# Gated hybrid RG-LRU and attention layer: PSUM bank reassignment around the Q projections and statistics, F32R RMS reductions, split Q tiles, and a reordered embedding and gate tail

A Trainium2 kernel in Tile, reviewed for correctness before it was run.

## The reference

~~~python
import jax, jax.numpy as jnp
from jax import lax
import numpy as np
D_MODEL = 1024
BATCH = 1
SEQ = 512
DEPTH = 1
D_RNN = D_MODEL
RNN_BLOCKS = 16
RNN_BLOCK_W = D_RNN // RNN_BLOCKS
CONV_W = 4
LRU_C = 8.0
HEAD_DIM = 64
N_Q_HEADS = D_MODEL // HEAD_DIM
N_KV_HEADS = 4
GQA_GROUP = N_Q_HEADS // N_KV_HEADS
WINDOW = 128
ATTN_BLOCK = WINDOW
ROPE_THETA = 10000.0
Q_W = N_Q_HEADS * HEAD_DIM
KV_W = N_KV_HEADS * HEAD_DIM
D_FF = 4 * D_MODEL
PLE_DIM = 256
NORM_EPS = 1e-6
IN_WIDTHS = [D_RNN, D_RNN, Q_W, KV_W, KV_W, D_MODEL, D_MODEL]
IN_TOTAL = int(sum(IN_WIDTHS))
SPLIT_IDX = [int(v) for v in np.cumsum(IN_WIDTHS)[:-1]]
kernel_name = 'hybrid_rglru_swa_sink_gated_block'
def _rmsnorm(t, g):
    tf = t.astype(jnp.float32)
    y = tf * lax.rsqrt(jnp.mean(tf * tf, axis=-1, keepdims=True) + NORM_EPS)
    return (y * g.astype(jnp.float32)).astype(t.dtype)
def _rope_tables(S):
    inv = ROPE_THETA ** (-jnp.arange(0, HEAD_DIM, 2, dtype=jnp.float32) / HEAD_DIM)
    ang = jnp.arange(S, dtype=jnp.float32)[:, None] * inv[None, :]
    return jnp.cos(ang), jnp.sin(ang)
def _rope(t, cos, sin):
    tf = t.astype(jnp.float32)
    t1, t2 = jnp.split(tf, 2, axis=-1)
    c = cos[None, :, None, :]
    s = sin[None, :, None, :]
    return jnp.concatenate([t1 * c - t2 * s, t2 * c + t1 * s], axis=-1).astype(t.dtype)
def _causal_conv(t, w, b):
    S = t.shape[1]
    tp = jnp.pad(t, ((0, 0), (CONV_W - 1, 0), (0, 0)))
    out = b + tp[:, 0:S] * w[0]
    for j in range(1, CONV_W):
        out = out + tp[:, j:j + S] * w[j]
    return out
def _rg_lru(xc, w_rg, b_rg, w_ig, b_ig, lam):
    B, S, _ = xc.shape
    xb = xc.reshape(B, S, RNN_BLOCKS, RNN_BLOCK_W)
    r = jax.nn.sigmoid(jnp.einsum('bshi,hij->bshj', xb, w_rg).reshape(B, S, D_RNN) + b_rg)
    i = jax.nn.sigmoid(jnp.einsum('bshi,hij->bshj', xb, w_ig).reshape(B, S, D_RNN) + b_ig)
    log_a = -LRU_C * r.astype(jnp.float32) * jax.nn.softplus(-lam.astype(jnp.float32))
    a = jnp.exp(log_a)
    mult = jnp.sqrt(-jnp.expm1(2.0 * log_a))
    bterm = mult * (i * xc).astype(jnp.float32)
    def combine(left, right):
        a1, b1 = left
        a2, b2 = right
        return a1 * a2, a2 * b1 + b2
    _, h = lax.associative_scan(combine, (a, bterm), axis=1)
    return h.astype(xc.dtype)
def _sliding_window_attention(q, k, v, q_gain, k_gain, sinks, cos, sin):
    B, S, _ = q.shape
    NB = S // ATTN_BLOCK
    q = _rope(_rmsnorm(q.reshape(B, S, N_Q_HEADS, HEAD_DIM), q_gain), cos, sin)
    k = _rope(_rmsnorm(k.reshape(B, S, N_KV_HEADS, HEAD_DIM), k_gain), cos, sin)
    v = v.reshape(B, S, N_KV_HEADS, HEAD_DIM)
    qb = q.reshape(B, NB, ATTN_BLOCK, N_KV_HEADS, GQA_GROUP, HEAD_DIM)
    def band(t):
        tb = t.reshape(B, NB, ATTN_BLOCK, N_KV_HEADS, HEAD_DIM)
        prev = jnp.pad(tb[:, :-1], ((0, 0), (1, 0), (0, 0), (0, 0), (0, 0)))
        return jnp.concatenate([prev, tb], axis=2)
    kb = band(k)
    vb = band(v)
    s = jnp.einsum('bnqkgd,bnckd->bnkgqc', qb, kb).astype(jnp.float32) * (HEAD_DIM ** -0.5)
    qi = jnp.arange(ATTN_BLOCK)[:, None]
    ci = jnp.arange(2 * ATTN_BLOCK)[None, :]
    diff = ATTN_BLOCK + qi - ci
    blk = jnp.arange(NB)[:, None, None]
    valid = (diff >= 0) & (diff < WINDOW) & ((blk - 1) * ATTN_BLOCK + ci >= 0)
    s = jnp.where(valid[None, :, None, None, :, :], s, -jnp.inf)
    sink = sinks.astype(jnp.float32).reshape(N_KV_HEADS, GQA_GROUP)[None, None, :, :, None, None]
    m = jnp.maximum(jnp.max(s, axis=-1, keepdims=True), sink)
    e = jnp.exp(s - m)
    probs = e / (jnp.sum(e, axis=-1, keepdims=True) + jnp.exp(sink - m))
    o = jnp.einsum('bnkgqc,bnckd->bnqkgd', probs.astype(v.dtype), vb)
    return o.reshape(B, S, Q_W)
def setup_inputs(seed: int = 0) -> dict:
    key = jax.random.key(seed)
    ks = jax.random.split(key, 24)
    f32 = jnp.float32
    L = DEPTH
    def nrm(k, shape, scale):
        return jax.random.normal(k, shape, f32) * scale
    u = jax.random.uniform(ks[10], (L, D_RNN), f32, minval=0.9, maxval=0.999)
    s_a = u ** (1.0 / LRU_C)
    lru_lambda = jnp.log(s_a) - jnp.log1p(-s_a)
    return {
        'x': nrm(ks[0], (BATCH, SEQ, D_MODEL), 1.0),
        'p': nrm(ks[1], (DEPTH, BATCH, SEQ, PLE_DIM), 1.0),
        'g_mix': 1.0 + nrm(ks[2], (L, D_MODEL), 0.02),
        'w_in': nrm(ks[3], (L, D_MODEL, IN_TOTAL), D_MODEL ** -0.5),
        'conv_w': nrm(ks[4], (L, CONV_W, D_RNN), CONV_W ** -0.5),
        'conv_b': nrm(ks[5], (L, D_RNN), 0.01),
        'w_rg': nrm(ks[6], (L, RNN_BLOCKS, RNN_BLOCK_W, RNN_BLOCK_W), RNN_BLOCK_W ** -0.5),
        'b_rg': nrm(ks[7], (L, D_RNN), 0.01),
        'w_ig': nrm(ks[8], (L, RNN_BLOCKS, RNN_BLOCK_W, RNN_BLOCK_W), RNN_BLOCK_W ** -0.5),
        'b_ig': nrm(ks[9], (L, D_RNN), 0.01),
        'lru_lambda': lru_lambda,
        'w_rnn_proj': nrm(ks[11], (L, D_RNN, D_MODEL), D_RNN ** -0.5),
        'q_gain': 1.0 + nrm(ks[12], (L, HEAD_DIM), 0.02),
        'k_gain': 1.0 + nrm(ks[13], (L, HEAD_DIM), 0.02),
        'sinks': nrm(ks[14], (L, N_Q_HEADS), 0.5),
        'w_attn_proj': nrm(ks[15], (L, Q_W, D_MODEL), Q_W ** -0.5),
        'w_out': nrm(ks[16], (L, D_MODEL, D_MODEL), D_MODEL ** -0.5),
        'g_mlp': 1.0 + nrm(ks[17], (L, D_MODEL), 0.02),
        'w_up': nrm(ks[18], (L, D_MODEL, D_FF), D_MODEL ** -0.5),
        'w_down': nrm(ks[19], (L, D_FF, D_MODEL), D_FF ** -0.5),
        'g_ple': 1.0 + nrm(ks[20], (L, D_MODEL), 0.02),
        'w_ple_gate': nrm(ks[21], (L, D_MODEL, D_MODEL), D_MODEL ** -0.5),
        'w_ple_proj': nrm(ks[22], (L, PLE_DIM, D_MODEL), PLE_DIM ** -0.5),
    }
def reference(x, p, g_mix, w_in, conv_w, conv_b, w_rg, b_rg, w_ig, b_ig, lru_lambda,
              w_rnn_proj, q_gain, k_gain, sinks, w_attn_proj, w_out, g_mlp, w_up, w_down,
              g_ple, w_ple_gate, w_ple_proj):
    S = x.shape[1]
    cos, sin = _rope_tables(S)
    for l in range(DEPTH):
        h = _rmsnorm(x, g_mix[l])
        z = h @ w_in[l]
        x_rnn, g_rnn, q, k, v, gate_a, gate_b = jnp.split(z, SPLIT_IDX, axis=-1)
        xc = _causal_conv(x_rnn, conv_w[l], conv_b[l])
        hr = _rg_lru(xc, w_rg[l], b_rg[l], w_ig[l], b_ig[l], lru_lambda[l])
        y_a = (hr * jax.nn.gelu(g_rnn)) @ w_rnn_proj[l]
        y_b = _sliding_window_attention(q, k, v, q_gain[l], k_gain[l], sinks[l], cos, sin) @ w_attn_proj[l]
        merged = jax.nn.sigmoid(gate_a) * y_a + jax.nn.sigmoid(gate_b) * y_b
        x = x + merged @ w_out[l]
        hm = _rmsnorm(x, g_mlp[l])
        x = x + jnp.square(jax.nn.relu(hm @ w_up[l])) @ w_down[l]
        e = p[l] @ w_ple_proj[l]
        x = x + e * jax.nn.sigmoid(_rmsnorm(x, g_ple[l]) @ w_ple_gate[l])
    return x
_drawn_inputs = setup_inputs
def setup_inputs(seed=0):
    import zlib
    import numpy as np
    out = dict(_drawn_inputs(seed))
    spreads = {}
    factors = {'g_mix': 7.687,
     'conv_b': 9.256,
     'b_rg': 57.987,
     'b_ig': 51.896,
     'q_gain': 8.0,
     'k_gain': 8.0,
     'sinks': 64.0,
     'g_mlp': 17.072,
     'g_ple': 200.0,
     'w_ple_gate': 29.144,
     'p': 8.0,
     'w_ple_proj': 8.0}
    for name, (base, spread) in spreads.items():
        noise = np.random.default_rng([zlib.crc32(name.encode()), seed]).standard_normal(out[name].shape)
        drawn = base * np.exp(spread * noise) if base else spread * noise
        out[name] = __import__('jax').numpy.asarray(drawn.astype(out[name].dtype))
    for name, factor in factors.items():
        out[name] = (out[name] * factor).astype(out[name].dtype)
    return out
~~~

## The kernel before

This version passed the check below.

~~~python
from contextlib import ExitStack
from functools import partial
import concourse.bass as bass
import concourse.tile as tile
from concourse import mybir
from concourse.masks import make_identity
from concourse._compat import with_exitstack
F32 = mybir.dt.float32
F32R = mybir.dt.float32r
AF = mybir.ActivationFunctionType
ALU = mybir.AluOpType
AX = mybir.AxisListType
PSUM = bass.MemoryType.PSUM
P = 128
S = 512
D = 1024
KC = D // P
HD = 64
NB = S // P
EPS = 1e-6
NEG = -3.0e38
U_QKV = 0
U_X = 12
U_GATE = 20
U_GB = 21
U_GA = 29
U_ATT = 37
U_G = 45
U_RNN = 53
U_OUT = 61
U_MLP = 69
U_PLE = 133
U_PG = 135
N_UNITS = 143
V_GMIX, V_GMLP, V_GPLE, V_CB, V_BRG, V_BIG, V_LAM, V_CW = 0, 8, 16, 24, 32, 40, 48, 56
N_VEC = 56 + 4 * 8
AHEAD = 3
F_BUFS = 24
W_BUFS = 4
N_WARM = 8
CUT = 4
LAG = 2
def weight_order():
    def run(u, n=KC):
        return list(range(u, u + n))
    o = run(U_QKV, 12) + run(U_GB) + run(U_GA)
    for m in range(KC + LAG):
        if m < KC:
            o.append(U_X + m)
        if m >= LAG:
            o.append(U_ATT + m - LAG)
    o += run(U_G) + run(U_RNN) + run(U_OUT) + run(U_MLP, 64) + run(U_PLE, 2) + run(U_PG)
    assert sorted(o + run(U_GATE, 1)) == list(range(N_UNITS))
    return o
@with_exitstack
def layer_kernel(ctx, tc, w_all, x_t, p_t, vecs, row, ctab, out_t):
    nc = tc.nc
    const = ctx.enter_context(tc.tile_pool(name="const", bufs=1))
    wp = ctx.enter_context(tc.tile_pool(name="wp", bufs=2))
    act = ctx.enter_context(tc.tile_pool(name="act", bufs=1))
    ps = ctx.enter_context(tc.tile_pool(name="ps", bufs=1, space=PSUM))
    E = mybir.EngineType
    ctx.enter_context(tc.manual_schedule(engines={E.PE, E.Activation, E.SP, E.Pool}))
    def rtile(name):
        return act.tile([P, 4, 2, S], F32R, tag="r", name=name, bufs=4)
    def rtiles(name):
        return [rtile(f"{name}{i}") for i in range(2)]
    def chunk(tiles, k):
        return tiles[k // 4][:, k % 4]
    def ftile(name):
        return act.tile([P, S], F32, tag="f", name=name, bufs=F_BUFS)
    def mm_ps(name):
        return ps.tile([P, S], F32, tag="mm", name=name, bufs=4)
    def tr_ps(name):
        return ps.tile([P, S], F32, tag="tr", name=name, bufs=2)
    order = weight_order()
    ready = {}
    def wissue(parts=1):
        u = order.pop(0)
        ready[u] = wsplit(u, wp, W_BUFS, parts)
    def wsplit(u, pool, bufs, parts=1):
        raw = wp.tile([P, 1024], F32, tag="wr", name=f"wr{u}", bufs=2)
        wh = pool.tile([P, 1024], F32R, tag="wh", name=f"wh{u}", bufs=bufs)
        wl = pool.tile([P, 1024], F32R, tag="wl", name=f"wl{u}", bufs=bufs)
        n = 1024 // parts
        cuts = [slice(i * n, (i + 1) * n) for i in range(parts)]
        for c in cuts:
            nc.sync.dma_start(raw[:, c], w_all[u][:, c])
        for c in cuts:
            nc.scalar.activation(wh[:, c], raw[:, c], AF.Copy)
            nc.vector.tensor_tensor(out=wl[:, c], in0=raw[:, c], in1=wh[:, c].bitcast(F32),
                                    op=ALU.subtract)
        return wh, wl
    def wload(u):
        while u not in ready or (order and len(ready) <= AHEAD):
            wissue()
        return ready.pop(u)
    def split(src, r):
        nc.scalar.activation(r[:, 0, :], src, AF.Copy)
        nc.vector.tensor_tensor(
            out=r[:, 1, :], in0=src, in1=r[:, 0, :].bitcast(F32), op=ALU.subtract
        )
    def split_scaled(src, scale, r):
        nc.scalar.activation(r[:, 0, :], src, AF.Copy, scale=scale)
        nc.vector.scalar_tensor_tensor(
            out=r[:, 1, :], in0=src, scalar=scale, in1=r[:, 0, :].bitcast(F32),
            op0=ALU.mult, op1=ALU.subtract,
        )
    def mm3(out, ah, al, bh, bl, start, stop):
        nc.tensor.matmul(out, ah, bh, start=start, stop=False)
        nc.tensor.matmul(out, ah, bl, start=False, stop=False)
        nc.tensor.matmul(out, al, bh, start=False, stop=stop)
    def proj(out, w, acts, ks=range(KC), kcs=KC, w0=0, t=slice(0, S)):
        wh, wl = w
        for k in ks:
            c = slice(w0 + k * P, w0 + (k + 1) * P)
            a = chunk(acts, k)
            mm3(out, wh[:, c], wl[:, c], a[:, 0, t], a[:, 1, t], k == 0, k == kcs - 1)
    vec = const.tile([P, N_VEC], F32, name="vec")
    nc.scalar.dma_start(vec, vecs)
    nc.scalar.preload_act_table(AF.Copy)
    tab = const.tile([P, 768], F32, name="tab")
    rowb = const.tile([P, 144], F32, name="rowb")
    sinkb, qg, kg = rowb[:, 0:16], rowb[:, 16:80], rowb[:, 80:144]
    cosv = tab[:, 0:128].rearrange("p (n d) -> p n d", d=32)
    sinv = tab[:, 128:256].rearrange("p (n d) -> p n d", d=32)
    neg, after = tab[:, 256:384], tab[:, 384:512]
    keep = tab[:, 512:640], tab[:, 640:768]
    ident = const.tile([P, P], F32, name="ident")
    make_identity(nc, ident)
    ones = const.tile([P, P], F32, name="ones")
    nc.gpsimd.memset(ones, 1.0)
    mhalf = const.tile([P, 16], F32, name="mhalf")
    nc.gpsimd.memset(mhalf, -0.5)
    def col(v, m):
        return vec[:, v + m : v + m + 1]
    def rms_bcast(sqacc, name):
        pb = tr_ps(f"pb_{name}")
        nc.tensor.matmul(pb, ones, sqacc, start=True, stop=True)
        ms = ftile(f"ms_{name}")
        nc.vector.tensor_scalar(out=ms, in0=pb, scalar1=1.0 / D, scalar2=EPS,
                                op0=ALU.mult, op1=ALU.add)
        y = act.tile([P, S], F32, tag="rb", name=f"rb_{name}", bufs=1)
        nc.scalar.activation(y, ms, AF.Abs_reciprocal_sqrt)
        t = ftile(f"nt_{name}")
        nc.vector.tensor_tensor(out=t, in0=y, in1=y, op=ALU.mult)
        nc.vector.tensor_tensor(out=t, in0=t, in1=ms, op=ALU.mult)
        nc.vector.tensor_scalar(out=t, in0=t, scalar1=-0.5, scalar2=1.5,
                                op0=ALU.mult, op1=ALU.add)
        nc.vector.tensor_tensor(out=y, in0=y, in1=t, op=ALU.mult)
        return y
    def warm_up():
        pw = tr_ps("pw")
        for _ in range(N_WARM):
            nc.tensor.matmul(pw[:, 0:P], ident, ident, start=True, stop=True)
    def sq_accumulate(src, acc, first, name):
        t = acc if first else ftile(f"sq_{name}")
        nc.scalar.activation(t, src, AF.Square)
        if not first:
            nc.gpsimd.tensor_tensor(out=acc, in0=acc, in1=t, op=ALU.add)
    xg = rtiles("xg")
    sqx = ftile("sqx")
    warm_up()
    xs = []
    for k in range(KC):
        xs.append(ftile(f"x{k}"))
        nc.sync.dma_start(xs[k], x_t[k * P : (k + 1) * P, :])
        split_scaled(xs[k], col(V_GMIX, k), chunk(xg, k))
        if k % 2 == 0 and k < 6:
            wissue(2 if k == 0 else 1)
    for k in range(KC):
        sq_accumulate(xs[k], sqx, k == 0, f"x{k}")
    nc.sync.dma_start(rowb, row.broadcast_to([P, 144]))
    nc.sync.dma_start(tab, ctab)
    att_scope = ExitStack()
    att = att_scope.enter_context(tc.tile_pool(name="att", bufs=1))
    kt = [att.tile([P, 4, S], F32R, name=f"kt{i}") for i in range(2)]
    vt = att.tile([P, NB, 256], F32, name="vt")
    def s_ps(name):
        return ps.tile([P, 4, 256], F32, tag="S", name=name, bufs=1)
    def qkv_group(grp, banks, after=()):
        for kp in range(4):
            wh, wl = wload(U_QKV + grp * 4 + kp)
            for kk in range(2):
                k = 2 * kp + kk
                c = slice(kk * S, (kk + 1) * S)
                a = chunk(xg, k)
                todo = [(n, i) for n in range(NB) for i in range(3)]
                if grp == k == 0:
                    todo.sort(key=lambda v: v[1] == 2)
                for n, i in todo:
                    part, w = ((0, wh), (1, wh), (0, wl))[i]
                    nc.tensor.matmul(banks[n], a[:, part, n * P : (n + 1) * P], w[:, c],
                                     start=k == 0 and i == 0, stop=k == KC - 1 and i == 2)
            if kp < len(after):
                after[kp]()
        return banks
    msx = const.tile([P, NB], F32, name="msx")
    rtok = const.tile([P, NB], F32, name="rtok")
    e64 = const.tile([P, NB], F32, name="e64")
    def token_stats():
        ptk = tr_ps("ptk")
        for n in range(NB):
            nc.tensor.matmul(ptk[:, 2 * n : 2 * n + 2], sqx[:, n * P : (n + 1) * P],
                             ones[:, 0:2], start=True, stop=True)
        nc.vector.tensor_scalar(
            out=msx, in0=ptk[:, 0 : 2 * NB].rearrange("p (n t) -> p n t", t=2)[:, :, 0],
            scalar1=1.0 / D, scalar2=EPS, op0=ALU.mult, op1=ALU.add)
        nc.vector.tensor_scalar(out=e64, in0=msx, scalar1=HD * EPS, scalar2=None, op0=ALU.mult)
        nc.gpsimd.tensor_tensor(out=rtok, in0=msx, in1=mhalf[:, 0:NB], op=ALU.pow)
    def rope_tables(gain, mul, name):
        cc = const.tile([P, NB, HD], F32, name=f"cc_{name}")
        ss = const.tile([P, NB, HD], F32, name=f"ss_{name}")
        g1 = gain[:, 0:32].unsqueeze(1).broadcast_to([P, NB, 32])
        g2 = gain[:, 32:64].unsqueeze(1).broadcast_to([P, NB, 32])
        tt = nc.gpsimd.tensor_tensor
        tt(out=cc[:, :, 0:32], in0=cosv, in1=g1, op=ALU.mult)
        tt(out=cc[:, :, 32:64], in0=cosv, in1=g2, op=ALU.mult)
        tt(out=ss[:, :, 0:32], in0=sinv, in1=g2, op=ALU.mult)
        tt(out=ss[:, :, 32:64], in0=sinv, in1=g1, op=ALU.mult)
        ts = nc.gpsimd.tensor_scalar
        ts(out=ss[:, :, 0:32], in0=ss[:, :, 0:32], scalar1=-mul, scalar2=1.0,
           op0=ALU.mult, op1=ALU.mult)
        if mul != 1.0:
            ts(out=ss[:, :, 32:64], in0=ss[:, :, 32:64], scalar1=mul, scalar2=1.0,
               op0=ALU.mult, op1=ALU.mult)
            ts(out=cc, in0=cc, scalar1=mul, scalar2=1.0, op0=ALU.mult, op1=ALU.mult)
        return cc, ss
    def big(name):
        return att.tile([P, 4, 256], F32, tag="sm", name=name, bufs=2)
    def k_side(banks):
        kraw = big("kraw")
        for n in range(NB):
            nc.scalar.activation(kraw[:, n, :], banks[n][:, 0:256], AF.Copy)
            nc.vector.tensor_copy(vt[:, n, :], banks[n][:, 256:512])
        return kraw
    def k_scale(kraw):
        kn = big("kn")
        nc.scalar.activation(kn, kraw, AF.Square)
        sc = att.tile([P, NB, 4], F32, name="sck")
        nc.vector.tensor_reduce(out=sc, in_=kn.rearrange("p n (h d) -> p n h d", d=HD),
                                axis=AX.X, op=ALU.add)
        nc.vector.tensor_tensor(out=sc, in0=sc, in1=e64.unsqueeze(2).broadcast_to([P, NB, 4]),
                                op=ALU.add)
        nc.gpsimd.tensor_tensor(out=sc, in0=sc,
                                in1=mhalf.rearrange("p (n h) -> p n h", h=4), op=ALU.pow)
        for n in range(NB):
            nc.gpsimd.tensor_scalar(out=vt[:, n, :], in0=vt[:, n, :],
                                    scalar1=rtok[:, n : n + 1], scalar2=1.0,
                                    op0=ALU.mult, op1=ALU.mult)
        return kn, sc
    def k_rope(kraw, kn, sc):
        def heads(t):
            return t.rearrange("p n (h d) -> p n h d", d=HD)
        def bc(t, lo, hi):
            return t[:, :, lo:hi].unsqueeze(2).broadcast_to([P, NB, 4, hi - lo])
        tt = nc.vector.tensor_tensor
        tt(out=heads(kn), in0=heads(kraw), in1=sc.unsqueeze(3).broadcast_to([P, NB, 4, HD]),
           op=ALU.mult)
        tt(out=heads(kraw), in0=heads(kn), in1=bc(cck, 0, HD), op=ALU.mult)
        for lo, hi in ((0, 32), (32, 64)):
            b = ftile(f"kb{lo}").rearrange("p (n h d) -> p n h d", h=4, d=32)
            src = heads(kn)[:, :, :, 32 - lo : 64 - lo]
            dst = heads(kraw)[:, :, :, lo:hi]
            tt(out=b, in0=src, in1=bc(ssk, lo, hi), op=ALU.mult)
            tt(out=dst, in0=dst, in1=b, op=ALU.add)
    def k_transpose(kraw):
        pts = [tr_ps(f"pkt{p}") for p in range(2)]
        for n in range(NB):
            for p in range(2):
                nc.tensor.transpose(pts[p][:, n * P : (n + 1) * P],
                                    kraw[:, n, p * P : (p + 1) * P], ident)
        for p in range(2):
            for j in range(2):
                own = slice(j * HD, (j + 1) * HD)
                src, h = pts[p][own, :], 2 * p + j
                nc.scalar.activation(kt[0][own, h, :], src, AF.Copy)
                nc.vector.tensor_tensor(out=kt[1][own, h, :], in0=src,
                                        in1=kt[0][own, h, :].bitcast(F32), op=ALU.subtract)
    def k_double():
        for h in range(4):
            own, other = (slice(i * HD, (i + 1) * HD) for i in (h % 2, 1 - h % 2))
            for t in kt:
                nc.sync.dma_start(t[other, h, :].bitcast(F32), t[own, h, :].bitcast(F32))
    q_raw, q_sc, q_rot, q_t = {}, {}, {}, {}
    def q_evac(j, banks):
        for n in range(NB):
            raw = ftile(f"q{j}{n}")
            if n % 2 == 0:
                nc.scalar.activation(raw, banks[n], AF.Copy)
            else:
                nc.vector.tensor_copy(raw, banks[n])
            q_raw[4 * j + n] = raw
    def q_scale(u):
        n = u % NB
        sq = ftile(f"asq_{u}")
        nc.scalar.activation(sq, q_raw[u], AF.Square)
        sc = att.tile([P, 8], F32, tag="sc", name=f"sc_{u}", bufs=4)
        nc.vector.tensor_reduce(out=sc, in_=sq.rearrange("p (h d) -> p h d", d=HD),
                                axis=AX.X, op=ALU.add)
        nc.vector.tensor_scalar(out=sc, in0=sc, scalar1=e64[:, n : n + 1],
                                scalar2=None, op0=ALU.add)
        nc.gpsimd.tensor_tensor(out=sc, in0=sc, in1=mhalf[:, 0:8], op=ALU.pow)
        q_sc[u] = sc
    def q_rope(u):
        n = u % NB
        src = q_raw.pop(u).rearrange("p (h d) -> p h d", d=HD)
        a = ftile(f"ra_{u}").rearrange("p (h d) -> p h d", d=HD)
        b = ftile(f"rb_{u}").rearrange("p (h d) -> p h d", d=HD)
        tt = nc.vector.tensor_tensor
        def tb(t, lo, hi):
            return t[:, n, lo:hi].unsqueeze(1).broadcast_to([P, 8, hi - lo])
        tt(out=a, in0=src, in1=tb(ccq, 0, HD), op=ALU.mult)
        tt(out=b[:, :, 0:32], in0=src[:, :, 32:64], in1=tb(ssq, 0, 32), op=ALU.mult)
        tt(out=b[:, :, 32:64], in0=src[:, :, 0:32], in1=tb(ssq, 32, 64), op=ALU.mult)
        tt(out=a, in0=a, in1=b, op=ALU.add)
        q_rot[u] = a
    def q_transpose(u):
        a = q_rot.pop(u)
        pt = tr_ps(f"pqt{u}")
        for i in range(4):
            nc.tensor.transpose(pt[:, i * P : (i + 1) * P],
                                a[:, 2 * i : 2 * i + 2, :].rearrange("p a d -> p (a d)"), ident)
        qt = att.tile([P, 2, 4, P], F32R, tag="qt", name=f"qt{u}", bufs=2)
        for j in range(2):
            own, other = (slice(i * HD, (i + 1) * HD) for i in (j, 1 - j))
            src = pt[own].rearrange("p (i t) -> p i t", t=P)
            nc.scalar.activation(qt[own, j], src, AF.Copy)
            nc.vector.tensor_tensor(out=qt[other, j], in0=src,
                                    in1=qt[own, j].bitcast(F32), op=ALU.subtract)
        q_t[u] = qt
    def window(u):
        n = u % NB
        return max(n - 1, 0), (2 if n else 1)
    probs, p_t_ = {}, {}
    def scores(u, g):
        kv = 2 * (u // NB) + g
        b0, nb = window(u)
        pss = s_ps(f"S{u}{g}")
        for i in range(4):
            for part in range(2):
                nc.tensor.matmul(pss[:, i, :], q_t[u][:, i % 2, 2 * g + i // 2, :],
                                 kt[part][:, kv, b0 * P : b0 * P + 256],
                                 start=part == 0, stop=part == 1)
        return pss
    def heads4(m):
        return m.unsqueeze(1).broadcast_to([P, 4, P])
    def softmax_max(u, g, pss):
        kv = 2 * (u // NB) + g
        sm = big(f"sm{u}{g}").rearrange("p a b -> p (a b)")[:, 0 : 4 * P]
        sm = sm.rearrange("p (i c) -> p i c", c=P)
        if u % NB:
            nc.scalar.activation(sm, pss[:, :, P : 2 * P], AF.Copy)
            nc.vector.copy_predicated(sm, heads4(after.bitcast(mybir.dt.int32)), pss[:, :, 0:P])
        else:
            nc.vector.tensor_tensor(out=sm, in0=pss[:, :, 0:P], in1=heads4(neg), op=ALU.add)
        st = att.tile([P, 4, 4], F32, tag="st", name=f"st{u}{g}", bufs=4)
        m, ngm = st[:, 0], st[:, 1]
        scg = q_sc[u][:, 4 * g : 4 * g + 4]
        sk = sinkb[:, 4 * kv : 4 * kv + 4]
        nc.vector.tensor_reduce(out=m, in_=sm, axis=AX.X, op=ALU.max)
        nc.vector.tensor_tensor(out=m, in0=m, in1=scg, op=ALU.mult)
        nc.vector.tensor_tensor(out=m, in0=m, in1=sk, op=ALU.max)
        nc.vector.tensor_scalar(out=ngm, in0=m, scalar1=-1.0, scalar2=None, op0=ALU.mult)
        nc.vector.tensor_tensor(out=st[:, 3], in0=sk, in1=m, op=ALU.subtract)
        probs[u, g] = sm, st
    def softmax_exp(u, g):
        sm, st = probs[u, g]
        for i in range(4):
            nc.scalar.activation(sm[:, i, :], sm[:, i, :], AF.Exp, bias=st[:, 1, i : i + 1],
                                 scale=q_sc[u][:, 4 * g + i : 4 * g + i + 1],
                                 accum_out=st[:, 2, i : i + 1])
        nc.scalar.activation(st[:, 3], st[:, 3], AF.Exp)
    def softmax_norm(u, g):
        sm, st = probs[u, g]
        den = st[:, 2]
        nc.vector.tensor_tensor(out=den, in0=den, in1=st[:, 3], op=ALU.add)
        nc.vector.reciprocal(den, den)
        for i in range(4):
            nc.gpsimd.tensor_scalar(out=sm[:, i, :], in0=sm[:, i, :],
                                    scalar1=den[:, i : i + 1], scalar2=1.0,
                                    op0=ALU.mult, op1=ALU.mult)
    def p_transpose(u, g):
        sm, _ = probs[u, g]
        pt = tr_ps(f"ppt{u}{g}")
        for i in range(4):
            nc.tensor.transpose(pt[:, i * P : (i + 1) * P], sm[:, i, :], ident)
        p_t_[u, g] = pt
    def p_evac(u, g):
        pt = p_t_.pop((u, g))
        n = window(u)[1]
        for kb in range(n):
            prt = ftile(f"pt{u}{g}{kb}")
            if n == 1:
                nc.scalar.activation(prt, pt, AF.Copy)
            else:
                nc.vector.tensor_tensor(out=prt.rearrange("p (i t) -> p i t", t=P),
                                        in0=pt.rearrange("p (i t) -> p i t", t=P),
                                        in1=heads4(keep[kb]), op=ALU.mult)
            p_t_[u, g, kb] = prt
    def pv(u):
        po = mm_ps(f"po{u}")
        b0, nb = window(u)
        for kb in range(nb):
            for g in range(2):
                kv = 2 * (u // NB) + g
                nc.tensor.matmul(po[g * HD : (g + 1) * HD, :],
                                 vt[:, b0 + kb, kv * HD : (kv + 1) * HD],
                                 p_t_.pop((u, g, kb)), start=kb == 0, stop=kb == nb - 1)
        return po.rearrange("p (i t) -> p i t", t=P)
    def o_split(u, po):
        t = slice(u % NB * P, (u % NB + 1) * P)
        oj = o[u // NB]
        nc.scalar.activation(oj[:, :, 0, t], po, AF.Copy)
        nc.vector.tensor_tensor(out=oj[:, :, 1, t], in0=po, in1=oj[:, :, 0, t].bitcast(F32),
                                op=ALU.subtract)
    kv_banks = [tr_ps("pkv0"), tr_ps("pkv1"), mm_ps("pkv2"), mm_ps("pkv3")]
    qkv_group(0, kv_banks)
    kraw = k_side(kv_banks)
    ccq, ssq = rope_tables(qg, 1.0, "q")
    cck, ssk = rope_tables(kg, 8.0, "k")
    norm = {}
    def first_stats():
        token_stats()
        norm["k"] = k_scale(kraw)
        norm["x"] = rms_bcast(sqx, "x")
    lam = vec[:, V_LAM : V_LAM + 8]
    sp = const.tile([P, 8, 6], F32, name="sp")
    e_, s_, s2, pl, rl, c4 = (sp[:, :, i] for i in range(6))
    nc.scalar.activation(e_, lam, AF.Abs)
    nc.scalar.activation(e_, e_, AF.Exp, scale=-1.0)
    nc.vector.tensor_scalar(out=s_, in0=e_, scalar1=2.0, scalar2=None, op0=ALU.add)
    nc.vector.reciprocal(s_, s_)
    nc.vector.tensor_tensor(out=s_, in0=s_, in1=e_, op=ALU.mult)
    nc.vector.tensor_tensor(out=s2, in0=s_, in1=s_, op=ALU.mult)
    nc.vector.tensor_scalar(out=pl, in0=s2, scalar1=1.0 / 17, scalar2=None, op0=ALU.mult)
    for d in (15, 13, 11, 9, 7, 5, 3):
        nc.vector.scalar_tensor_tensor(out=pl, in0=pl, scalar=1.0 / d, in1=s2,
                                       op0=ALU.add, op1=ALU.mult)
    nc.vector.scalar_tensor_tensor(out=pl, in0=pl, scalar=1.0, in1=s_,
                                   op0=ALU.add, op1=ALU.mult)
    nc.vector.tensor_scalar(out=rl, in0=lam, scalar1=-1.0, scalar2=0.0,
                            op0=ALU.mult, op1=ALU.max)
    nc.vector.tensor_scalar(out=rl, in0=rl, scalar1=4.0, scalar2=None, op0=ALU.mult)
    cs = const.tile([P, 2, 8], F32, name="cs")
    nc.vector.scalar_tensor_tensor(out=cs[:, 0, :], in0=pl, scalar=8.0, in1=rl,
                                   op0=ALU.mult, op1=ALU.add)
    nc.vector.tensor_scalar(out=cs[:, 1, :], in0=cs[:, 0, :], scalar1=-2.0, scalar2=None,
                            op0=ALU.mult)
    q_banks = [mm_ps("pq00"), mm_ps("pq01")]
    q_wide = s_ps("pq02").rearrange("p a b -> p (a b)")
    q_banks += [q_wide[:, 0:S], q_wide[:, S : 2 * S]]
    qkv_group(1, q_banks, [
        first_stats,
        lambda: k_rope(kraw, *norm["k"]),
    ])
    q_evac(0, q_banks)
    def q_first():
        q_scale(0)
        q_rope(0)
        q_scale(1)
    q_banks = [mm_ps(f"pq1{n}") for n in range(NB)]
    qkv_group(2, q_banks, [
        lambda: (k_transpose(kraw), q_first()),
        k_double,
        lambda: q_transpose(0),
    ])
    rb = norm["x"]
    q_evac(1, q_banks)
    o = [rtile("o0"), rtile("o1")]
    gates = []
    def gate_evac(pg, name):
        gt = ftile(name)
        nc.vector.tensor_tensor(out=gt, in0=pg, in1=rb, op=ALU.mult)
        gates.append(gt)
    fills = [U_GB + m for m in range(KC)] + [U_GA + m for m in range(KC)]
    for u in range(8):
        s0 = scores(u, 0)
        softmax_max(u, 0, s0)
        w0 = wload(fills[len(gates)])
        p0 = mm_ps(f"pgate_{u}_0")
        proj(p0, w0, xg)
        if u:
            p_transpose(u - 1, 1)
            p_evac(u - 1, 1)
        softmax_exp(u, 0)
        if u < 7:
            q_rope(u + 1)
        softmax_norm(u, 0)
        if u < 6:
            q_scale(u + 2)
        gate_evac(p0, f"gate_{u}_0")
        s1 = scores(u, 1)
        if u:
            o_split(u - 1, pv(u - 1))
        softmax_max(u, 1, s1)
        w1 = wload(fills[len(gates)])
        p1 = mm_ps(f"pgate_{u}_1")
        proj(p1, w1, xg, range(0, CUT))
        if u < 7:
            q_transpose(u + 1)
        softmax_exp(u, 1)
        softmax_norm(u, 1)
        proj(p1, w1, xg, range(CUT, KC))
        gate_evac(p1, f"gate_{u}_1")
        p_transpose(u, 0)
        p_evac(u, 0)
    gb, ga = gates[:KC], gates[KC:]
    rnn = None
    hr = [None] * KC
    conv, gw, batch = {}, [], []
    def x_scale(m, px):
        xb = ftile(f"xb{m}")
        nc.vector.tensor_tensor(out=xb, in0=px, in1=rb, op=ALU.mult)
        xc = rnn.tile([P, S], F32, tag="h", name=f"xc{m}", bufs=KC)
        nc.scalar.activation(xc, xb, AF.Identity, bias=col(V_CB, m), scale=col(V_CW + 24, m))
        conv[m] = xb, xc
    def x_conv(m):
        xb, xc = conv[m]
        for j in range(3):
            sft = 3 - j
            nc.vector.scalar_tensor_tensor(
                out=xc[:, sft:], in0=xb[:, : S - sft], scalar=col(V_CW + 8 * j, m),
                in1=xc[:, sft:], op0=ALU.mult, op1=ALU.add)
        xr = rnn.tile([P, 2, S], F32R, tag="xr", name=f"xr{m}", bufs=3)
        split(xc, xr)
        conv[m] = xc, xr
    def gate_unit(m):
        xc, xr = conv.pop(m)
        halves = [slice(0, HD), slice(HD, P)]
        pgs = [tr_ps(f"pg{m}_{j}") for j in range(2)]
        c = slice(m * P, (m + 1) * P)
        for i, (w, part) in enumerate(((0, 0), (0, 1), (1, 0))):
            for pg, rows in zip(pgs, halves):
                nc.tensor.matmul(pg, gw[w][rows, c], xr[rows, part, :],
                                 start=i == 0, stop=i == 2)
        r = ftile(f"r{m}")
        ig = rnn.tile([P, S], F32, tag="ig", name=f"ig{m}", bufs=4)
        for j, pg in enumerate(pgs):
            own, other = halves[j], halves[1 - j]
            nc.scalar.activation(r[own], pg[own], AF.Sigmoid, bias=col(V_BRG, m)[own])
            nc.scalar.activation(ig[own], pg[other], AF.Sigmoid, bias=col(V_BIG, m)[other])
        return m, xc, (r, ig)
    def gate_post(m, xc, both):
        r, ig = both
        nc.gpsimd.tensor_tensor(out=ig, in0=ig, in1=xc, op=ALU.mult)
        nc.scalar.activation(xc, r, AF.Tanh, scale=cs[:, 0, m : m + 1])
        batch.append((m, r, ig, xc))
    def decay_exp(pair):
        for m, r, ig, t in pair:
            nc.scalar.activation(r, r, AF.Exp, scale=cs[:, 1, m : m + 1])
    def decay(pair):
        for m, r, ig, t in pair:
            nc.vector.scalar_tensor_tensor(out=r, in0=r, scalar=1.0, in1=t,
                                           op0=ALU.add, op1=ALU.mult)
            nc.vector.tensor_scalar(out=r, in0=r, scalar1=-1.0, scalar2=1.0,
                                    op0=ALU.mult, op1=ALU.add)
        for m, r, ig, t in pair:
            nc.scalar.activation(t, t, AF.Sqrt)
    def scan(m, r, ig, t):
        nc.vector.scalar_tensor_tensor(out=t, in0=r, scalar=1.0, in1=t,
                                       op0=ALU.add, op1=ALU.mult)
        nc.vector.tensor_tensor(out=ig, in0=t, in1=ig, op=ALU.mult)
        nc.vector.tensor_tensor_scan(t, r, ig, 0.0, ALU.mult, ALU.add)
        hr[m] = t
    rnn_scope = ExitStack()
    later = [[], []]
    def att_evac(m, py):
        nc.vector.tensor_tensor(out=gb[m], in0=py, in1=gb[m], op=ALU.mult)
    py_last = None
    for m in range(KC + LAG):
        if m < KC:
            w = wload(U_X + m)
            px = mm_ps(f"px{m}")
            proj(px, w, xg, range(0, 4))
            if m == 0:
                p_transpose(7, 1)
                p_evac(7, 1)
            proj(px, w, xg, range(4, 8))
            if m == 0:
                po = pv(7)
                o_split(7, po)
                att_scope.close()
                rnn = rnn_scope.enter_context(tc.tile_pool(name="rnn", bufs=1))
                gw += wsplit(U_GATE, rnn, 1)
        if py_last:
            att_evac(*py_last)
        for f in later.pop(0):
            f()
        later.append([])
        if m < KC:
            x_scale(m, px)
        if LAG <= m < KC + LAG - 1:
            g = gate_unit(m - LAG)
        if m < KC:
            x_conv(m)
        for gt in gb[m : m + 1] or ga[4 * (m - KC) : 4 * (m - KC) + 4]:
            nc.scalar.activation(gt, gt, AF.Sigmoid)
        if m >= LAG:
            w = wload(U_ATT + m - LAG)
            py_last = m - LAG, mm_ps(f"pyb{m - LAG}")
            if m < KC + LAG - 1:
                gate_post(*g)
            proj(py_last[1], w, o)
            if m == KC + LAG - 1:
                gate_post(*gate_unit(m - LAG))
        if len(batch) == 2:
            pair = list(batch)
            batch.clear()
            decay_exp(pair)
            later[0].append(partial(decay, pair))
            later[1] += [partial(scan, *p) for p in pair]
    att_evac(*py_last)
    ys = rtiles("y")
    for m in range(KC):
        w = wload(U_G + m)
        pg = mm_ps(f"pgl{m}")
        proj(pg, w, xg)
        for f in later.pop(0) if later else ():
            f()
        gl = ftile(f"gl{m}")
        nc.vector.tensor_tensor(out=gl, in0=pg, in1=rb, op=ALU.mult)
        nc.scalar.activation(gl, gl, AF.Gelu_apprx_tanh)
        nc.vector.tensor_tensor(out=gl, in0=gl, in1=hr[m], op=ALU.mult)
        split(gl, chunk(ys, m))
    rnn_scope.close()
    ple = ctx.enter_context(tc.tile_pool(name="ple", bufs=1))
    mg = rtiles("mg")
    first = [(wload(U_RNN + m), mm_ps(f"pya{m}")) for m in range(2)]
    for w, py in first:
        proj(py, w, ys, range(0, KC - 1))
    for m in range(KC):
        w, py = first[m] if m < 2 else (wload(U_RNN + m), mm_ps(f"pya{m}"))
        proj(py, w, ys, range(KC - 1 if m < 2 else 0, KC))
        nc.vector.tensor_tensor(out=ga[m], in0=py, in1=ga[m], op=ALU.mult)
        nc.vector.tensor_tensor(out=ga[m], in0=ga[m], in1=gb[m], op=ALU.add)
        split(ga[m], chunk(mg, m))
    def reload(m):
        xk = ftile(f"xr{m}")
        nc.sync.dma_start(xk, x_t[m * P : (m + 1) * P, :])
        return xk
    x1, x1g = [reload(0)], rtiles("x1g")
    sq1 = ftile("sq1")
    for m in range(KC):
        w = wload(U_OUT + m)
        if m + 1 < KC:
            x1.append(reload(m + 1))
        po = mm_ps(f"pout{m}")
        proj(po, w, mg)
        nc.vector.tensor_tensor(out=x1[m], in0=po, in1=x1[m], op=ALU.add)
        split_scaled(x1[m], col(V_GMLP, m), chunk(x1g, m))
        sq_accumulate(x1[m], sq1, m == 0, f"x1_{m}")
    pr = ple.tile([P, 2, 2, S], F32R, name="pr")
    for k in range(2):
        pk = ftile(f"pk{k}")
        nc.sync.dma_start(pk, p_t[k * P : (k + 1) * P, :])
        split(pk, pr[:, k])
    sq2 = ftile("sq2")
    x2g = None
    for grp in range(4):
        us = rtiles(f"u{grp}_")
        for m in range(KC):
            w = wload(U_MLP + 16 * grp + m)
            pu = mm_ps(f"pu{grp}_{m}")
            proj(pu, w, x1g)
            if grp == 0 and m == 0:
                r1 = rms_bcast(sq1, "x1")
            y = ftile(f"up{grp}_{m}")
            nc.vector.tensor_tensor(out=y, in0=pu, in1=r1, op=ALU.mult)
            nc.vector.scalar_tensor_tensor(out=y, in0=y, scalar=0.0, in1=y,
                                           op0=ALU.max, op1=ALU.mult)
            split(y, chunk(us, m))
        if grp == 3:
            x2g = rtiles("x2g")
        for m in range(KC):
            w = wload(U_MLP + 16 * grp + 8 + m)
            pd = mm_ps(f"pd{grp}_{m}")
            proj(pd, w, us)
            nc.vector.tensor_tensor(out=x1[m], in0=pd, in1=x1[m], op=ALU.add)
            if grp == 3:
                split_scaled(x1[m], col(V_GPLE, m), chunk(x2g, m))
                sq_accumulate(x1[m], sq2, m == 0, f"x2_{m}")
    es = []
    for m in range(KC):
        if m % 4 == 0:
            w = wload(U_PLE + m // 4)
        pe = mm_ps(f"pe{m}")
        proj(pe, w, [pr], range(2), 2, (m % 4) * 256)
        e = ftile(f"e{m}")
        nc.scalar.activation(e, pe, AF.Copy)
        es.append(e)
    stores = []
    def store():
        m, t, y = stores.pop(0)
        nc.sync.dma_start(out_t[m * P : (m + 1) * P, t], y)
    for m in range(KC):
        w = wload(U_PG + m)
        parts = 2 if m == KC - 1 else 1
        for i in range(parts):
            pg = mm_ps(f"ppg{m}_{i}")
            t = slice(i * S // parts, (i + 1) * S // parts)
            proj(pg[:, t], w, x2g, t=t)
            if m == 0:
                r2 = rms_bcast(sq2, "x2")
            y = ftile(f"pgt{m}_{i}")[:, t]
            nc.vector.tensor_tensor(out=y, in0=pg[:, t], in1=r2[:, t], op=ALU.mult)
            nc.scalar.activation(y, y, AF.Sigmoid)
            nc.vector.tensor_tensor(out=y, in0=y, in1=es[m][:, t], op=ALU.mult)
            nc.vector.tensor_tensor(out=y, in0=y, in1=x1[m][:, t], op=ALU.add)
            stores.append((m, t, y))
        while len(stores) > (1 if order else 0):
            store()
def _units(w):
    import numpy as np
    n = w.shape[1] // P
    return np.ascontiguousarray(
        w.reshape(KC, P, n, P).transpose(2, 1, 0, 3)).reshape(n, P, KC * P)
def _pack(i):
    import numpy as np
    w_in = i["w_in"][0]
    xr, gr, q, k, v, ga, gb = np.split(w_in, [1024, 2048, 3072, 3328, 3584, 4608], axis=1)
    units = []
    for w in (np.concatenate([k, v], axis=1), q[:, :512], q[:, 512:]):
        units.append(w.reshape(4, 2, P, 512).transpose(0, 2, 1, 3).reshape(4, P, 1024))
    units.append(_units(xr))
    gate = np.zeros((P, KC, 2, 64), np.float32)
    for gi, w in enumerate((i["w_rg"][0], i["w_ig"][0])):
        for b in range(16):
            m, j = b // 2, b % 2
            gate[64 * j : 64 * j + 64, m, (gi + j) % 2, :] = w[b]
    units.append(gate.reshape(1, P, 1024))
    heads = [8 * j + 4 * g + c for j in range(2) for c in range(4) for g in range(2)]
    wa = i["w_attn_proj"][0].reshape(16, 64, 1024)[heads].reshape(1024, 1024)
    units += [_units(gb), _units(ga), _units(wa), _units(gr), _units(i["w_rnn_proj"][0]),
              _units(i["w_out"][0])]
    up, down = i["w_up"][0], i["w_down"][0]
    for g in range(4):
        units.append(_units(up[:, g * 1024 : (g + 1) * 1024]))
        units.append(_units(down[g * 1024 : (g + 1) * 1024]))
    units.append(i["w_ple_proj"][0].reshape(2, P, 2, 4, P).transpose(2, 1, 3, 0, 4)
                 .reshape(2, P, 1024))
    units.append(_units(i["w_ple_gate"][0]))
    w_all = np.concatenate(units, axis=0)
    assert w_all.shape == (N_UNITS, P, 1024)
    b_ig = i["b_ig"][0].reshape(8, 2, 64)[:, ::-1]
    vs = [i["g_mix"][0], i["g_mlp"][0], i["g_ple"][0], i["conv_b"][0], i["b_rg"][0],
          b_ig, i["lru_lambda"][0], *i["conv_w"][0]]
    vecs = np.concatenate([a.reshape(8, P).T for a in vs], axis=1)
    row = np.concatenate([i["sinks"][0], i["q_gain"][0], i["k_gain"][0]]).reshape(1, 144)
    inv = (10000.0 ** (-np.arange(0, 64, 2) / 64)).astype(np.float32)
    ang = np.arange(S, dtype=np.float32)[:, None] * inv[None, :]
    tabs = [t.reshape(NB, P, 32).transpose(1, 0, 2).reshape(P, 128)
            for t in (np.cos(ang), np.sin(ang))]
    qi, ci = np.arange(P)[:, None], np.arange(P)[None, :]
    own = ci <= qi
    ctab = np.concatenate(tabs + [np.where(own, 0.0, NEG), ~own, ~own.T, own.T],
                          axis=1).astype(np.float32)
    c = np.ascontiguousarray
    return {
        "in_w_all": c(w_all), "in_x_t": c(i["x"][0].T), "in_p_t": c(i["p"][0, 0].T),
        "in_vecs": c(vecs), "in_row": c(row), "in_ctab": c(ctab),
    }
def kernel(**inputs):
    import numpy as np
    import concourse.bacc as bacc
    from concourse.bass_utils import run_bass_kernel_spmd
    arrays = _pack({k: np.asarray(v) for k, v in inputs.items()})
    nc = bacc.Bacc("TRN2", target_bir_lowering=False, num_devices=1)
    args = [nc.dram_tensor(n, a.shape, mybir.dt.from_np(a.dtype), kind="ExternalInput").ap()
            for n, a in arrays.items()]
    out = nc.dram_tensor("out_0", (D, S), F32, kind="ExternalOutput").ap()
    with tile.TileContext(nc) as tc:
        layer_kernel(tc, *args, out)
    r = run_bass_kernel_spmd(nc, [arrays], core_ids=[0])
    return np.ascontiguousarray(r.results[0]["out_0"].T).reshape(1, S, D)
~~~

## The change

The change removes TensorE stalls. The cross-partition RMS sums become two single-pass F32R matmuls over a high/low split instead of one full fp32 matmul, and the first statistics move to the two-bank `S` buffer so that the Q groups can rotate through free banks. The transposed Q tiles are split per head parity, the score matmuls alternate PSUM banks, and part of the first gate projection runs before the first scores. At the end, the embedding projection for chunks 4 to 7 is interleaved with the PLE gate and read straight from PSUM.

~~~diff
--- before.py
+++ after.py
@@ -48,9 +48,9 @@
         if m < KC:
             o.append(U_X + m)
         if m >= LAG:
             o.append(U_ATT + m - LAG)
-    o += run(U_G) + run(U_RNN) + run(U_OUT) + run(U_MLP, 64) + run(U_PLE, 2) + run(U_PG)
+    o += run(U_G) + run(U_RNN) + run(U_OUT) + run(U_MLP, 64) + run(U_PLE, 1) + run(U_PG, 5) + run(U_PLE + 1, 1) + run(U_PG + 5, 3)
     assert sorted(o + run(U_GATE, 1)) == list(range(N_UNITS))
     return o
 @with_exitstack
 def layer_kernel(ctx, tc, w_all, x_t, p_t, vecs, row, ctab, out_t):
@@ -127,17 +127,23 @@
     neg, after = tab[:, 256:384], tab[:, 384:512]
     keep = tab[:, 512:640], tab[:, 640:768]
     ident = const.tile([P, P], F32, name="ident")
     make_identity(nc, ident)
-    ones = const.tile([P, P], F32, name="ones")
-    nc.gpsimd.memset(ones, 1.0)
+    ones = const.tile([P, P], F32R, name="ones")
+    nc.gpsimd.memset(ones.bitcast(F32), 1.0)
     mhalf = const.tile([P, 16], F32, name="mhalf")
     nc.gpsimd.memset(mhalf, -0.5)
     def col(v, m):
         return vec[:, v + m : v + m + 1]
-    def rms_bcast(sqacc, name):
-        pb = tr_ps(f"pb_{name}")
-        nc.tensor.matmul(pb, ones, sqacc, start=True, stop=True)
+    def sq_split(sqacc, name):
+        sqs = [act.tile([P, S], F32R, tag="f", name=f"sq{i}_{name}", bufs=F_BUFS) for i in "hl"]
+        nc.scalar.activation(sqs[0], sqacc, AF.Copy)
+        nc.vector.tensor_tensor(out=sqs[1], in0=sqacc, in1=sqs[0].bitcast(F32), op=ALU.subtract)
+        return sqs
+    def rms_bcast(sqs, name, pb=None):
+        pb = tr_ps(f"pb_{name}") if pb is None else pb
+        for part in range(2):
+            nc.tensor.matmul(pb, ones, sqs[part], start=part == 0, stop=part == 1)
         ms = ftile(f"ms_{name}")
         nc.vector.tensor_scalar(out=ms, in0=pb, scalar1=1.0 / D, scalar2=EPS,
                                 op0=ALU.mult, op1=ALU.add)
         y = act.tile([P, S], F32, tag="rb", name=f"rb_{name}", bufs=1)
@@ -198,12 +204,12 @@
     msx = const.tile([P, NB], F32, name="msx")
     rtok = const.tile([P, NB], F32, name="rtok")
     e64 = const.tile([P, NB], F32, name="e64")
     def token_stats():
-        ptk = tr_ps("ptk")
+        ptk = stat[:, 0:S]
         for n in range(NB):
             nc.tensor.matmul(ptk[:, 2 * n : 2 * n + 2], sqx[:, n * P : (n + 1) * P],
-                             ones[:, 0:2], start=True, stop=True)
+                             ones[:, 0:2].bitcast(F32), start=True, stop=True)
         nc.vector.tensor_scalar(
             out=msx, in0=ptk[:, 0 : 2 * NB].rearrange("p (n t) -> p n t", t=2)[:, :, 0],
             scalar1=1.0 / D, scalar2=EPS, op0=ALU.mult, op1=ALU.add)
         nc.vector.tensor_scalar(out=e64, in0=msx, scalar1=HD * EPS, scalar2=None, op0=ALU.mult)
@@ -320,15 +326,15 @@
         pt = tr_ps(f"pqt{u}")
         for i in range(4):
             nc.tensor.transpose(pt[:, i * P : (i + 1) * P],
                                 a[:, 2 * i : 2 * i + 2, :].rearrange("p a d -> p (a d)"), ident)
-        qt = att.tile([P, 2, 4, P], F32R, tag="qt", name=f"qt{u}", bufs=2)
+        qt = [att.tile([P, 4, P], F32R, tag="qt", name=f"qt{u}{j}", bufs=4) for j in range(2)]
         for j in range(2):
             own, other = (slice(i * HD, (i + 1) * HD) for i in (j, 1 - j))
             src = pt[own].rearrange("p (i t) -> p i t", t=P)
-            nc.scalar.activation(qt[own, j], src, AF.Copy)
-            nc.vector.tensor_tensor(out=qt[other, j], in0=src,
-                                    in1=qt[own, j].bitcast(F32), op=ALU.subtract)
+            nc.scalar.activation(qt[j][own], src, AF.Copy)
+            nc.vector.tensor_tensor(out=qt[j][other], in0=src,
+                                    in1=qt[j][own].bitcast(F32), op=ALU.subtract)
         q_t[u] = qt
     def window(u):
         n = u % NB
         return max(n - 1, 0), (2 if n else 1)
@@ -336,11 +342,11 @@
     def scores(u, g):
         kv = 2 * (u // NB) + g
         b0, nb = window(u)
         pss = s_ps(f"S{u}{g}")
-        for i in range(4):
+        for i in (0, 2, 1, 3):
             for part in range(2):
-                nc.tensor.matmul(pss[:, i, :], q_t[u][:, i % 2, 2 * g + i // 2, :],
+                nc.tensor.matmul(pss[:, i, :], q_t[u][i % 2][:, 2 * g + i // 2, :],
                                  kt[part][:, kv, b0 * P : b0 * P + 256],
                                  start=part == 0, stop=part == 1)
         return pss
     def heads4(m):
@@ -376,11 +382,12 @@
         den = st[:, 2]
         nc.vector.tensor_tensor(out=den, in0=den, in1=st[:, 3], op=ALU.add)
         nc.vector.reciprocal(den, den)
         for i in range(4):
-            nc.gpsimd.tensor_scalar(out=sm[:, i, :], in0=sm[:, i, :],
-                                    scalar1=den[:, i : i + 1], scalar2=1.0,
-                                    op0=ALU.mult, op1=ALU.mult)
+            eng = nc.vector if (u, g) == (7, 1) else nc.gpsimd
+            eng.tensor_scalar(out=sm[:, i, :], in0=sm[:, i, :],
+                              scalar1=den[:, i : i + 1], scalar2=1.0,
+                              op0=ALU.mult, op1=ALU.mult)
     def p_transpose(u, g):
         sm, _ = probs[u, g]
         pt = tr_ps(f"ppt{u}{g}")
         for i in range(4):
@@ -419,12 +426,13 @@
     kraw = k_side(kv_banks)
     ccq, ssq = rope_tables(qg, 1.0, "q")
     cck, ssk = rope_tables(kg, 8.0, "k")
     norm = {}
+    sqs_x = sq_split(sqx, "x")
     def first_stats():
         token_stats()
         norm["k"] = k_scale(kraw)
-        norm["x"] = rms_bcast(sqx, "x")
+        norm["x"] = rms_bcast(sqs_x, "x", stat[:, S : 2 * S])
     lam = vec[:, V_LAM : V_LAM + 8]
     sp = const.tile([P, 8, 6], F32, name="sp")
     e_, s_, s2, pl, rl, c4 = (sp[:, :, i] for i in range(6))
     nc.scalar.activation(e_, lam, AF.Abs)
@@ -446,11 +454,10 @@
     nc.vector.scalar_tensor_tensor(out=cs[:, 0, :], in0=pl, scalar=8.0, in1=rl,
                                    op0=ALU.mult, op1=ALU.add)
     nc.vector.tensor_scalar(out=cs[:, 1, :], in0=cs[:, 0, :], scalar1=-2.0, scalar2=None,
                             op0=ALU.mult)
-    q_banks = [mm_ps("pq00"), mm_ps("pq01")]
-    q_wide = s_ps("pq02").rearrange("p a b -> p (a b)")
-    q_banks += [q_wide[:, 0:S], q_wide[:, S : 2 * S]]
+    stat = s_ps("stat").rearrange("p a b -> p (a b)")
+    q_banks = [mm_ps("pq00"), mm_ps("pq01"), tr_ps("pq02"), tr_ps("pq03")]
     qkv_group(1, q_banks, [
         first_stats,
         lambda: k_rope(kraw, *norm["k"]),
     ])
@@ -458,9 +465,10 @@
     def q_first():
         q_scale(0)
         q_rope(0)
         q_scale(1)
-    q_banks = [mm_ps(f"pq1{n}") for n in range(NB)]
+    q_wide = s_ps("pq10").rearrange("p a b -> p (a b)")
+    q_banks = [q_wide[:, 0:S], q_wide[:, S : 2 * S], mm_ps("pq12"), mm_ps("pq13")]
     qkv_group(2, q_banks, [
         lambda: (k_transpose(kraw), q_first()),
         k_double,
         lambda: q_transpose(0),
@@ -474,13 +482,15 @@
         nc.vector.tensor_tensor(out=gt, in0=pg, in1=rb, op=ALU.mult)
         gates.append(gt)
     fills = [U_GB + m for m in range(KC)] + [U_GA + m for m in range(KC)]
     for u in range(8):
+        w0 = wload(fills[len(gates)])
+        p0 = mm_ps(f"pgate_{u}_0")
+        early = 0 if u else 2
+        proj(p0, w0, xg, range(0, early))
         s0 = scores(u, 0)
         softmax_max(u, 0, s0)
-        w0 = wload(fills[len(gates)])
-        p0 = mm_ps(f"pgate_{u}_0")
-        proj(p0, w0, xg)
+        proj(p0, w0, xg, range(early, KC))
         if u:
             p_transpose(u - 1, 1)
             p_evac(u - 1, 1)
         softmax_exp(u, 0)
@@ -649,8 +659,9 @@
         proj(po, w, mg)
         nc.vector.tensor_tensor(out=x1[m], in0=po, in1=x1[m], op=ALU.add)
         split_scaled(x1[m], col(V_GMLP, m), chunk(x1g, m))
         sq_accumulate(x1[m], sq1, m == 0, f"x1_{m}")
+    sqs_1 = sq_split(sq1, "x1")
     pr = ple.tile([P, 2, 2, S], F32R, name="pr")
     for k in range(2):
         pk = ftile(f"pk{k}")
         nc.sync.dma_start(pk, p_t[k * P : (k + 1) * P, :])
@@ -663,9 +674,9 @@
             w = wload(U_MLP + 16 * grp + m)
             pu = mm_ps(f"pu{grp}_{m}")
             proj(pu, w, x1g)
             if grp == 0 and m == 0:
-                r1 = rms_bcast(sq1, "x1")
+                r1 = rms_bcast(sqs_1, "x1")
             y = ftile(f"up{grp}_{m}")
             nc.vector.tensor_tensor(out=y, in0=pu, in1=r1, op=ALU.mult)
             nc.vector.scalar_tensor_tensor(out=y, in0=y, scalar=0.0, in1=y,
                                            op0=ALU.max, op1=ALU.mult)
@@ -679,37 +690,45 @@
             nc.vector.tensor_tensor(out=x1[m], in0=pd, in1=x1[m], op=ALU.add)
             if grp == 3:
                 split_scaled(x1[m], col(V_GPLE, m), chunk(x2g, m))
                 sq_accumulate(x1[m], sq2, m == 0, f"x2_{m}")
-    es = []
-    for m in range(KC):
-        if m % 4 == 0:
-            w = wload(U_PLE + m // 4)
-        pe = mm_ps(f"pe{m}")
-        proj(pe, w, [pr], range(2), 2, (m % 4) * 256)
-        e = ftile(f"e{m}")
-        nc.scalar.activation(e, pe, AF.Copy)
-        es.append(e)
+    sqs_2 = sq_split(sq2, "x2")
     stores = []
     def store():
         m, t, y = stores.pop(0)
         nc.sync.dma_start(out_t[m * P : (m + 1) * P, t], y)
+    def embed(m, w, t):
+        pe = mm_ps(f"pe{m}_{t.start}")
+        proj(pe[:, t], w, [pr], range(2), 2, (m % 4) * 256, t=t)
+        return pe
+    def finish(m, e, y, t):
+        nc.vector.tensor_tensor(out=y[:, t], in0=e[:, t], in1=y[:, t], op=ALU.mult)
+        nc.vector.tensor_tensor(out=y[:, t], in0=y[:, t], in1=x1[m][:, t], op=ALU.add)
+        stores.append((m, t, y[:, t]))
+    full = slice(0, S)
+    es = []
+    w = wload(U_PLE)
+    for m in range(4):
+        es.append(ftile(f"e{m}"))
+        nc.scalar.activation(es[m], embed(m, w, full), AF.Copy)
+    w_e = None
     for m in range(KC):
         w = wload(U_PG + m)
+        pg = mm_ps(f"ppg{m}")
+        proj(pg, w, x2g)
+        if m == 0:
+            r2 = rms_bcast(sqs_2, "x2")
+        if m == 4:
+            w_e = wload(U_PLE + 1)
+        y = ftile(f"pgt{m}")
         parts = 2 if m == KC - 1 else 1
-        for i in range(parts):
-            pg = mm_ps(f"ppg{m}_{i}")
-            t = slice(i * S // parts, (i + 1) * S // parts)
-            proj(pg[:, t], w, x2g, t=t)
-            if m == 0:
-                r2 = rms_bcast(sq2, "x2")
-            y = ftile(f"pgt{m}_{i}")[:, t]
-            nc.vector.tensor_tensor(out=y, in0=pg[:, t], in1=r2[:, t], op=ALU.mult)
-            nc.scalar.activation(y, y, AF.Sigmoid)
-            nc.vector.tensor_tensor(out=y, in0=y, in1=es[m][:, t], op=ALU.mult)
-            nc.vector.tensor_tensor(out=y, in0=y, in1=x1[m][:, t], op=ALU.add)
-            stores.append((m, t, y))
-        while len(stores) > (1 if order else 0):
+        cuts = [slice(i * S // parts, (i + 1) * S // parts) for i in range(parts)]
+        for t in cuts:
+            nc.vector.tensor_tensor(out=y[:, t], in0=pg[:, t], in1=r2[:, t], op=ALU.mult)
+            nc.scalar.activation(y[:, t], y[:, t], AF.Sigmoid)
+        for t in cuts:
+            finish(m, es[m] if m < 4 else embed(m, w_e, t), y, t)
+        while len(stores) > (1 if m < KC - 1 else 0):
             store()
 def _units(w):
     import numpy as np
     n = w.shape[1] // P
~~~

## The check

The check is the build for the chip, then a run in the instruction-level simulator with its race detector on. The run must end, and the outputs must be finite and agree with the reference within bounds. The ways it can end:

A. it passes
B. a data race: two accesses to the same memory (SBUF, PSUM or DRAM) that nothing orders, a PSUM bank conflict among them
C. a semaphore race: a wait that different increments can meet, or an increment or clear that is not ordered with a wait and can change what the wait sees
D. deadlock or hang: instructions wait on each other for ever, whether the build finds the cycle, the simulator stops, or the run times out
E. NaN or inf turns up in an output or on the way
F. wrong values: finite, but they differ from the reference by more than the check allows
G. a read of memory that was never written or still holds another tile's data, or an access out of bounds
H. the build refuses the kernel: no space, an operand or instruction that the hardware rules do not allow, or a check of the builder such as low-precision accumulation
I. the chip stops the program with an error

## The review, before the run

PE, Activation, SP and Pool run in program order. The main risk is therefore a first write that waits on an older tile whose last access comes later on a blocked queue.

**Weight ring (4 `wh`/`wl` slots).** The order now ends PLE0, PG0–4, PLE1, PG5–7, and the `wload` calls follow it exactly. `w_e = wload(U_PLE + 1)` is held across three later `wload` calls, so it needs a count.
- At `wload(U_PG + 4)` the slots hold PG4, PLE1, PG5 and PG6.
- The `w_e` load issues PG7, the last unit, into PG4's slot. `proj(pg, w, x2g)` for m = 4 is already emitted.
- `order` is then empty, so nothing can displace PLE1. Safe.

**PSUM.** `mm` 4 + `tr` 2 + `S` 2 is still 8 banks.
- Group 1 uses two fresh `mm` slots. `pq02`/`pq03` reuse the `tr` slots of `pkv0`/`pkv1`, which `k_side` has drained.
- `stat` takes `S`. `ptk` is its first bank and `pb` its second, so the DVE read of `ptk` does not share a bank with the `pb` matmuls.
- Group 2's `pq10` waits for the `msx` and `ms` reads, both emitted during group 1. `pq12`/`pq13` reuse drained `mm` slots.
- `k_transpose` takes `tr` after `q_evac(0)`. `S00` waits for `q_evac(1)`, also emitted earlier. There is no cycle.

**Accumulation bits.**
- The two `pb` matmuls use `start=part == 0` alone in their bank.
- `for i in (0, 2, 1, 3)` closes each group before the other half of its bank starts. The later start clears bits only; the finished data remains, as the Trainium skill's PSUM page states.
- `proj(p0, w0, xg, range(0, early))` followed by `range(early, KC)` gives one start at k = 0 and one stop at k = 7. For u > 0 the first call is empty.

**`f` slots (24).** `sq_split` adds two tiles of the same 2 KiB size.
- Around groups 0 and 1, `sqx`, the split pair and a few temporaries are live.
- The pair is dead before the gates accumulate, so the attention peak of about 20 is unchanged.
- Later, eight `x1` tiles, the accumulator, the pair and short temporaries fit.

**Q tiles.** Four [P, 4, P] slots replace two [P, 2, 4, P] slots, with equal bytes and still two `u` values. `q_t[u][i % 2][:, 2 * g + i // 2, :]` selects the same data. `q_transpose(u + 1)` follows `scores(u, 1)`.

**Queue order.**
- Moving `wload` ahead of `scores` makes Activation wait on PE only for the previous gate projection (for u = 0, the matmuls of group 2), which is already emitted on PE.
- `sq_split(sqx)` waits on Pool additions emitted earlier, whose squares are earlier on Activation.
- `stat` is bound before `first_stats` runs.

**Tail.**
- `embed` writes `pe[:, t]` and `finish` reads the same `t`, so no unwritten columns are read.
- `finish` has one PSUM and one SBUF input. The offset `(m % 4) * 256` matches the packed PLE layout.
- Both halves of m = 7 are stored, because the last trip drains `stores` to zero.

**(7, 1) normalisation on `nc.vector`.** The operands are the same as on Pool and all in SBUF. Tile orders the `reciprocal` before its pointer-scalar use.

**Numerics.** 1.0 is exact in F32R. High plus low retains the sum of squares about as well as the three-product projections. `token_stats` stays fp32 through `ones[:, 0:2].bitcast(F32)`.

**Least trusted place.** `nc.gpsimd.memset(ones.bitcast(F32), 1.0)` fills an F32R matmul operand through an F32 view. A builder rule that the producer must itself write F32R would refuse it. The accepted version already does something close: `k_double` writes F32R `kt` through `.bitcast(F32)` and matmuls read it. That producer is a DMA, so some doubt remains. The value needs no rounding.

Chances: A 81%, B 3%, C 1%, D 4%, E 1%, F 2%, G 1%, H 6%, I 1%.

Forecast: A

## The result

The version passed the check. It also gave the right result on a Trainium2 chip.

## Which parts matter

Each of these was run through the same check:

- the change without its part at lines 52 to 132 (from `o += run(U_G) + run(U_RNN) + run(U_OUT) + run(U_MLP, 64) + run(U_PLE, `) of the kernel before: was refused by the build ("AssertionError: matmul: lhsT has dtype dt.float32 and rhs dt.float32r; when either input is float32 or float32r both must have the same dtype (the compiler back end fails NEFF generation with NCC_IBIR034 "Mixing of 32-bit and non-32-bit Matmult inputs not supported"); tensor_copy one operand into a tile of the other's dtype /   line 460, in layer_kernel: qkv_group(1, q_banks, [ /   line 202, in qkv_group: after[kp]()")

## Why

The kernel passed the simulator check and gave the right result on a Trainium2 chip. Below is what holds at the riskiest places. Apart from the one variant, the slips described were not run.

**Operand dtypes of the statistics matmuls.** `rms_bcast` now multiplies `ones` by `sqs[part]`, both F32R. `token_stats` keeps `sqx` in fp32 and pairs it with `ones[:, 0:2].bitcast(F32)`.

One variant was run without the part that makes `ones` F32R. The build refused it: "lhsT has dtype dt.float32 and rhs dt.float32r". The trace leads through `after[kp]()` in group 1. In that variant `token_stats` still has two fp32 operands, so the refused call is the one in `rms_bcast`. By the same rule, leaving out the bitcast in `token_stats` should also be refused. The full version built, so `nc.gpsimd.memset(ones.bitcast(F32), 1.0)` is accepted as the producer of an F32R operand.

**The PSUM slots in group 1.** `pq02` and `pq03` hold both `tr` slots until `q_evac(0, q_banks)`, emitted after the group. `first_stats` runs inside the group and must not ask for `tr`. It does not: `ptk = stat[:, 0:S]` and `stat[:, S : 2 * S]` put both results in the `S` buffer.

Suppose the third argument of the `rms_bcast` call for "x" were dropped.
- In code order the waiter comes first: the first `pb` matmul, after the kp = 0 matmuls of group 1.
- The holder's last accesses come later: the rest of group 1 and then `q_evac(0, q_banks)`.
- PE is in program order, so the matmul would wait for work queued behind it, which is a deadlock.

**The next users of those slots.** `pq10` takes `S` after the `msx` and `ms` reads, both emitted in group 1. `k_transpose` takes `tr` after `q_evac(0, q_banks)`, and group 2 itself uses only `S` and `mm`. The first score tile follows `q_evac(1, q_banks)`. Each wait points at work already emitted.

**The weight held across trips.** `w_e` serves m = 4 to 7. `wload(U_PG + 4)` leaves PLE1, PG5 and PG6 ready. `wload(U_PLE + 1)` then issues PG7 into PG4's slot, after `proj(pg, w, x2g)` for m = 4. `order` is now empty and nothing more is issued. With one further unit in `order`, the next `wload` would need a slot while PLE1, PG5, PG6 and PG7 hold all four, and PLE1's embeds for m = 5 to 7 and the gate matmuls of the other three are emitted later.

**Accumulation.** In `for i in (0, 2, 1, 3)` each two-matmul group closes before the next starts. Columns 0 and 1 share a bank, and the start of column 1 clears only bits, not data (the Trainium skill, page "PSUM — Partial Sum Buffer"). Interleaving the parts of 0 and 1 would have lost a partial sum. The split gate projection has one start at k = 0 and one stop at k = 7.

**Numerics.** The low part is the residue of the rounded high part, and 1.0 multiplies both.

**Not settled.** The variant removed the new weight order together with the `ones` change and was refused at the dtype. It says nothing about the order. No run isolates the bank moves, the split `qt` tiles or the tail, and no run gives the error margin of the F32R sums.

## On a chip

For this version the chip run is reported as right, so the F32R sums and the new bank use held there. The check counts a PSUM bank conflict as a data race, and none was reported. On a chip, two engines meeting in one bank and quadrant raise an error, and colliding reads mostly return wrong data (the Trainium skill, page "PSUM — Partial Sum Buffer"). How closely the simulator models F32R rounding rests on nothing shown.

## The review in hindsight

The forecast was right. The step that decided it was the count of slots in emission order: `stat` out of the `tr` slots during group 1, and the last weight unit issued before `w_e` has to survive three more `wload` calls. Both counts agree with the code.

One gap shows in the numerics paragraph. It says, rightly, that "`token_stats` stays fp32 through `ones[:, 0:2].bitcast(F32)`" and treats that as a matter of precision. The variant shows that matmul operand dtypes are a build rule: if either is float32 or float32r, both must match. The review as printed does not compare the operand dtypes of the two `ones` matmuls pair by pair under H. Its doubt there went to the `memset` through an F32 view, which the successful build has closed.

## What to carry to other kernels

When a shared constant changes dtype, list every matmul that reads it and compare both operands: the build refuses float32 with float32r. When statistics run inside an open accumulation group on an in-order engine, check that their PSUM tile does not come from a ring whose slots that group still holds. When a weight is held across several loads of a ring, count what is still to be issued before its last use.
